# Hybrid layer: dilated window attention, state-space scan, normalised output projection

A Trainium2 kernel in Tile, and a series of changes to it. Each change is traced through the code, then its result is given.

The first phase projects the input with fp32r matmuls split into high and low parts, runs the convolution and state-space scan, and stores intermediates in DRAM tiles. The second phase walks 8 head pairs, 3 dilations, 4 blocks and 2 halves in one software-pipelined loop. Each trip writes `scores` for step i, `transposes` for step i-2 and `values` for step i-3, and the `at` actions follow that last step. Pool combines the previous pair's three dilations with softmax weights that went through `d_st` and `d_wd`; a tail then multiplies both branches by the output weights, adds residuals and normalises. `manual_schedule` fixes the written order on the listed engines, and Tile supplies semaphores and hands each slot on when the earlier tile's accesses are done.

## The inputs

The reference program's inputs, by name, type and shape:

~~~text
x: float32 [1, 2048, 1024]
w_in: float32 [1, 1024, 6672]
conv_w: float32 [1, 4, 1536]
conv_b: float32 [1, 1536]
dt_bias: float32 [1, 16]
a_log: float32 [1, 16]
d_skip: float32 [1, 16]
att_norm_g: float32 [1, 1024]
ssm_norm_g: float32 [1, 1024]
w_out: float32 [1, 2048, 1024]
ln_g: float32 [1, 1024]
ln_b: float32 [1, 1024]
~~~

## The kernel

This version passes the check below. Parts that the changes do not touch are left out, as marked.

~~~python
from contextlib import ExitStack
import numpy as np
import concourse.bass as bass
import concourse.tile as tile
from concourse import mybir
from concourse._compat import with_exitstack
F32 = mybir.dt.float32
F32R = mybir.dt.float32r
AF = mybir.ActivationFunctionType
OP = mybir.AluOpType
PSUM = bass.MemoryType.PSUM
DRAM = bass.MemoryType.DRAM
S = 2048
D = 1024
NR = 16
NJ = 128
BIG = 1.0e30
EPS = 1e-5
RR = [4 * (r % 4) + r // 4 for r in range(NR)]
OPTS = dict(schedule_with_timeline_sim=True)
ALPHA = float(np.float32(2.0 ** 0.25))
@with_exitstack
def hybrid_layer(ctx, tc, xb, xc, w52, wv, wdt, convw, convb, dtb, alog, dskp, gcol, wout,
                 lng, lnb, tabs, cst, out):
    nc = tc.nc
    def dap(t, off, ap):
        return bass.AP(tensor=t.tensor, offset=t.offset + off, ap=ap)
    ORDER = [*range(8, 16), *range(8)]
    consts = ctx.enter_context(tc.tile_pool(name="consts", bufs=1))
    dram = ctx.enter_context(tc.tile_pool(name="scr", bufs=1, space=DRAM))
    def dtile(name, shape):
        return dram.tile(shape, F32, name=name, tag=name)
# ... lines 33 to 49 left out
    ident = consts.tile([128, 128], F32, name="ident")
    one = consts.tile([128, 1], F32, name="one")
    nc.gpsimd.memset(one, 1.0)
    epst = consts.tile([128, 1], F32, name="epst")
    nc.gpsimd.memset(epst, EPS)
    gc = consts.tile([128, 16], F32, name="gc")
    LEFT = ("B11", "T1", "B21", "T2", "B22", "T4", "T3")
    with ExitStack() as c1:
        pp = c1.enter_context(tc.tile_pool(name="pp", bufs=5, space=PSUM))
        ss = c1.enter_context(tc.tile_pool(name="ss", bufs=3, space=PSUM))
        tp = c1.enter_context(tc.tile_pool(name="tp", bufs=1, reuse_waits="tile"))
        T = {}
        def home(nm, x, dt=F32R):
            return tp.tile([128, 4, 512], dt, name=f"T{nm}{x}")
        wp = c1.enter_context(tc.tile_pool(name="wp", bufs=1, reuse_waits="tile"))
        ev = c1.enter_context(tc.tile_pool(name="ev", bufs=6, reuse_waits="tile"))
        late = c1.enter_context(tc.tile_pool(name="late", bufs=1))
        sd, H = None, None
        later, count = {}, [0]
        def after(n, f):
            later.setdefault(count[0] + n, []).append(f)
        def flush():
            while later.get(count[0]):
                later[count[0]].pop(0)()
            count[0] += 1
        class Tokens:
# ... lines 76 to 83 left out
            def tiles(self):
                self.r["X"] = [wp.tile([128, 512], F32, name="wr", bufs=7) for _ in range(4)]
            BLOCK = {"R11": 0, "R12": 1, "R21": 2, "R22": 3}
            def load(self, nm, queue, ks=(0, 1, 2, 3), n=4):
                src = xb[self.p, self.BLOCK[nm]]
                few = nm == "R12" and not self.wide
# ... lines 90 to 95 left out
                for k in ks[::n]:
                    t = self.r["X"][k] if few else self.r[nm][:, k:k + n].rearrange("p k t -> p (k t)")
                    queue.dma_start(t, src[:, 512 * k:512 * (k + n)])
            def at(self, nm, s):
                return self.r["X"][s.start] if nm == "X" else self.r[nm][:, s]
            def minus(self, o, a, b, ks, place=None):
# ... lines 102 to 108 left out
            def split(self, nm, src, ks):
                if ks[0] == 0:
                    T[nm] = [home(nm, x) for x in "hl"]
                for s in self.cut(ks, (src,)):
                    h, l, r = T[nm][0][:, s], T[nm][1][:, s], self.at(src, s)
                    if src == "X":
                        h, l = h[:, 0], l[:, 0]
                    nc.scalar.copy(h, r)
                    nc.vector.tensor_tensor(l, r, h.bitcast(F32), op=OP.subtract)
            @staticmethod
            def cut(ks, names):
                n = 1 if "X" in names else 2
                return [slice(k, k + min(n, len(ks))) for k in ks[::n]]
            STEPS = {"B11": ("split", "B11", "R11"), "T1r": ("minus", "T1", "X", "R11", ("B22", "l")),
# ... lines 123 to 133 left out
        def column_load(q, ct0, ct1, queue, part=False):
            def load(nm, ct, h):
                q[nm] = wp.tile([128, 4, 128], F32, name="wr", bufs=7)
                queue.dma_start(q[nm], w52[ct][:, 4 * h:4 * h + 4, :])
            def first():
                if not part:
                    q["S1"] = wp.tile([128, 4, 128], F32, name="wr", bufs=7)
                load("A11", ct0, 0)
            steps = [first, lambda: load("A12", ct0, 1), lambda: load("A22", ct1, 1)]
            return steps if part else steps + [lambda: load("A21", ct1, 0)]
        def wide_load(q, s, pool):
            def load(nm, queue, ks=(0, 1, 2, 3)):
                ci, kh = int(nm[1]) - 1, int(nm[2]) - 1
                if ks[0] == 0:
                    q[nm] = pool.tile([128, 4, 256], F32, name=nm) if nm != "A12" else wp.tile([128, 4, 256], F32, name="w4")
                a, b = ks[0], ks[-1] + 1
                queue.dma_start(q[nm][:, a:b].rearrange("p k c -> p (k c)"), wv[s, ci, kh][:, 256 * a:256 * b])
            q["S1"] = pool.tile([128, 4, 256], F32, name="S1")
            return load
        class Slots:
            def __init__(self, wide):
                self.wide, self.t, self.two = wide, {}, {}
            def __getitem__(self, i):
                if i not in self.t:
                    if self.wide:
                        self.t[i] = wp.tile([128, 2, 4, 256], F32R, name="w", bufs=3)
                    elif i == 4:
                        self.t[i] = wp.tile([128, 2, 4, 128], F32R, name="w4")
                    else:
                        j, x = (i // 2, i % 2) if i < 4 else (2, i - 5)
                        if j not in self.two:
                            self.two[j] = wp.tile([128, 2, 2, 4, 128], F32R, name="w", bufs=3)
                        self.t[i] = self.two[j][:, x]
                return self.t[i]
        SUMS = (1, 3, 4, 6)
# ... lines 169 to 177 left out
            def sums():
                tt("S1", "A21", "A22", OP.add)
                tt("A21", "A11", "A21")
            def third():
                tt("A12", "A12", "A11")
                two(3, "A11")
# ... lines 184 to 196 left out
        def wide_reload(W, s):
            def step(i):
                nc.gpsimd.dma_start(W[i].rearrange("p a k c -> p (a k c)"), d_wv[s, i])
            return [lambda i=i: step(i) for i in range(7)]
        def keep(ps):
            e = ev.tile([128, 512], F32, name="ev")
            nc.scalar.copy(e, ps)
            return e
        def products(W, fin, to=None):
# ... lines 206 to 221 left out
            pa, pd, pc, pb = [pp.tile([128, 512], F32, name="pp") for _ in range(4)]
# ... lines 223 to 244 left out
        def wide_products(W, fin, ramp=False, more=lambda nm: None):
# ... lines 246 to 257 left out
            def put(ci, q, a, e, op=OP.add):
                for b in range(2):
                    nc.vector.tensor_tensor(e[b], a[b], e[b], op=op)
                    after(1, lambda b=b: fin(ci, q, b, e[b]))
            both = lambda ps: [keep(x) for x in ps]
            t = [pp.tile([128, 512], F32, name="pp") for _ in range(4)]
            pa, pc = t[0::2], t[1::2]
            def first():
                p5.extend(both(mm(pc, 1)))
                more("T1")
                flush()
            def second():
                put(0, 0, mm([ss.tile([128, 512], F32, name="ss") for _ in range(2)], 2), p1)
                more("B21")
                flush()
# ... lines 273 to 285 left out
            pd = [ss.tile([128, 512], F32, name="ss") for _ in range(2)]
# ... lines 287 to 293 left out
        def fin_v(s, p):
            def f(ci, q, b, e):
                for x in range(2):
                    nc.sync.dma_start(dap(d_v[0], 4 * (8 * p + 4 * q + 2 * b + x) * D + 512 * s + 256 * ci,
                                          [[64 * D, 32], [D, 4], [1, 256]]), e[:, 256 * x:256 * x + 256])
            return f
        def steps_of(p, pool, wd):
            banks = {0: pp.tile([128, 512], F32, name="pp")}
            e = pool.tile([128, 512], F32, name="de")
            def sums(nm):
                c, a, x = {"B11": (0, 0, 0), "T1": (1, 0, None), "B21": (0, 1, 1), "B22": (1, 1, 2)}[nm]
                if c not in banks:
                    banks[c] = ss.tile([128, 512], F32, name="ss")
# ... lines 307 to 313 left out
            def turn():
                ps = ss.tile([128, 512], F32, name="ss")
                for r in range(4):
                    nc.tensor.transpose(ps[:, 96 * r:96 * r + 96], e[0:96, r * NJ:r * NJ + NJ], ident[0:96, 0:96])
                y = pool.tile([128, 3, 4, 32], F32, name="dt4")
# ... lines 319 to 324 left out
            return sums, turn
        def split_w(e, hf, raw, t):
            g = gc[:, e:e + 1]
            nc.scalar.activation(t[:, 0], raw, AF.Copy, scale=g)
            nc.vector.scalar_tensor_tensor(t[:, 1], raw, g, t[:, 0].bitcast(F32), op0=OP.mult, op1=OP.subtract)
            after(2, lambda: nc.gpsimd.dma_start(d_wo[e][:, :, hf * 512:hf * 512 + 512], t.bitcast(F32)))
        def wout_load(pool, j):
            e, hf = j // 2, j % 2
            raw = pool.tile([128, 512], F32, name="woraw", bufs=3)
            nc.scalar.dma_start(raw, wout[e * 128:e * 128 + 128, hf * 512:hf * 512 + 512])
            after(3, lambda: split_w(e, hf, raw, pool.tile([128, 2, 512], F32R, name="wot", bufs=4)))
        def fin_z(p, i):
            def f(ci, q, e):
                nc.scalar.activation(e, e, AF.Silu)
                s = 512 * (2 * p + q)
                nc.sync.dma_start(d_za[i + ci][:, s:s + 512], e)
            return f
        def fin_qk(p, i, to):
            def f(ci, q, e):
                s = 512 * (2 * p + q)
                nc.sync.dma_start(to[i + ci][:, s:s + 512], e)
            return f
        def fin_zs(p, i):
            t = cp.tile([128, 16, 2, 8, 8], F32, name="ez", bufs=1)
# ... lines 349 to 356 left out
        def fin_u(i):
            def f(ci, q, e):
                nc.sync.dma_start(d_cu[i + ci][:, q], e)
            return f
        def conv_tile(i, U):
            u = cp.tile([128, 19, NJ], F32, name="U", bufs=2)
# ... lines 363 to 367 left out
        def conv_fin(i, U):
            def f(ci, q, e):
                nc.vector.tensor_copy(U[ci][:, 1 + q, 1:NJ], U[ci][:, 17 + q, 0:NJ - 1])
                if (ci, q) in ((1, 0), (0, 1)):
                    for n, g in conv_steps(U[ci], i + ci):
                        after(n + (3 if i == 10 else 5) * ci, g)
            return f
        def conv_steps(U, i):
            acc, out = {}, []
            def first(c):
                acc[c] = ss.tile([128, 512], F32, name="ss")
                nc.scalar.activation(acc[c], U[:, 4 * c:4 * c + 4, :].rearrange("p s j -> p (s j)"), AF.Copy,
                                     scale=cw[:, i, 0:1])
            def tap(c, j):
                nc.vector.scalar_tensor_tensor(acc[c], U[:, 4 * c + j:4 * c + j + 4, :].rearrange("p s j -> p (s j)"),
                                               cw[:, i, j:j + 1], acc[c], op0=OP.mult, op1=OP.add)
            def last(c):
                if c == 0:
                    out.append(cp.tile([128, 16, NR, 8], F32, name="co", bufs=1))
# ... lines 387 to 407 left out
        def decays(dp):
            nonlocal cs
            ones = dp.tile([128, 128], F32, name="ones")
            nc.gpsimd.memset(ones, 1.0)
            dtbt = dp.tile([128, 16], F32, name="dtbt")
            nc.sync.dma_start(dtbt, dtb)
            al = dp.tile([128, 16], F32, name="al")
# ... lines 415 to 417 left out
            xr = dp.tile([128, 16, 16], F32, name="xr")
# ... lines 419 to 422 left out
            u = dp.tile([128, 16, 16], F32, name="u")
            nc.scalar.activation(u, xr, AF.Abs)
            nc.scalar.activation(u, u, AF.Exp, scale=-1.0)
            z = dp.tile([128, 16, 16], F32, name="z")
# ... lines 427 to 430 left out
            z2 = dp.tile([128, 16, 16], F32, name="z2")
            nc.vector.tensor_tensor(z2, z, z, op=OP.mult)
            h = dp.tile([128, 16, 16], F32, name="h")
# ... lines 434 to 445 left out
            adt = dp.tile([128, 16, 16], F32, name="adt")
            nc.vector.tensor_tensor(adt, dts, bb(al), op=OP.mult)
            yield
            pc = ss.tile([128, 512], F32, name="ss")
# ... lines 450 to 452 left out
            cs = late.tile([128, 16, 16], F32, name="wdr")
# ... lines 454 to 458 left out
            pt2 = ss.tile([128, 512], F32, name="ss")
# ... lines 460 to 462 left out
            cst2 = dp.tile([128, 2, 128], F32, name="cst2")
            nc.vector.tensor_copy(cst2, pt2[:, 0:256].rearrange("p (i l) -> p i l", l=128))
            nc.sync.dma_start(dap(d_cs, 0, [[128, 128], [128 * 128, 2], [1, 128]]), cst2)
        def copy_v(s, b):
            o = (b % 4 * 512 + b // 4 * 16) * D + 512 * s
            nc.gpsimd.dma_start(dap(d_v[1], b * 128 * D + 512 * s, [[16 * D, 8], [D, 16], [1, 512]]),
                                dap(d_v[0], o, [[64 * D, 8], [D, 16], [1, 512]]))
# ... lines 470 to 472 left out
        def ssd_load(n, g):
            A = dict(n=n, g=g)
            A["xs"] = xs = sd.tile([128, 4, 128], F32, name="xs", bufs=3)
            nc.scalar.dma_start(xs, d_xs[g][n])
            A["bc"] = bc = sd.tile([128, 2, 128], F32, name="bc", bufs=3)
            nc.scalar.dma_start(bc, d_bc[g][:, n])
            return A
        def ssd_decay(A):
            n, g = A["n"], A["g"]
            A["csb"] = csb = sd.tile([128, 8, 128], F32, name="csb", bufs=1)
            nc.scalar.dma_start(csb, dap(d_cs, (n * 16 + g * 8) * 128, [[0, 128], [128, 8], [1, 128]]))
        def ssd1(A):
            n, g, xs, bc, csb = [A[k] for k in ("n", "g", "xs", "bc", "csb")]
            px = ss.tile([128, 512], F32, name="ss")
            for c in range(4):
                nc.tensor.transpose(px[:, c * 128:(c + 1) * 128], xs[:, c, :], ident)
            A["xdt"] = xdt = sd.tile([128, 512], F32, name="xdt")
            nc.vector.tensor_tensor(h64(xdt), h64(px), b64(dts, n, g), op=OP.mult)
            A["pb"] = pb = ss.tile([128, 512], F32, name="ss")
            nc.tensor.transpose(pb[:, 0:128], bc[:, 0, :], ident)
            nc.tensor.matmul(pb[:, 128:256], bc[:, 0, :], bc[:, 1, :], start=True, stop=True)
            if n < 15:
                A["bs"] = bs = [sd.tile([128, 128], F32R, name=f"bs{p}", bufs=b) for p, b in (("h", 2), ("l", 1))]
                nc.scalar.copy(bs[0], pb[:, 0:128])
                A["xde"] = xde = sd.tile([128, 512], F32, name="xde")
                nc.gpsimd.tensor_tensor(h64(xde), h64(xdt), b64(een, n, g), op=OP.mult)
            A["mt"] = mt = sd.tile([128, 8, 128], F32, name="mt")
# ... lines 500 to 502 left out
        def ssd2(A):
# ... lines 504 to 509 left out
            if n < 15:
                A["xds"] = xds = [sd.tile([128, 512], F32R, name=f"xde{p}") for p in "hl"]
                nc.scalar.copy(xds[0], A["xde"])
                nc.gpsimd.tensor_tensor(xds[1], A["xde"], xds[0].bitcast(F32), op=OP.subtract)
            if n:
                A["e2"] = e2 = sd.tile([128, 4, 128], F32, name="e2")
# ... lines 516 to 518 left out
        def ssd3(A):
            g = A["g"]
            A["xd"] = xd = sd.tile([128, 4, 128], F32, name="xd")
            A["zt"] = zt = sd.tile([128, 2, 4, 64], F32, name="zt", bufs=1)
            nc.scalar.dma_start(zt, d_zs[g][A["n"]])
        def ssd4(A):
            n, g, xdt, mt, xd = [A[k] for k in ("n", "g", "xdt", "mt", "xd")]
            if n:
                po = ss.tile([128, 512], F32, name="ss")
# ... lines 528 to 534 left out
            pd = ss.tile([128, 512], F32, name="ss")
# ... lines 536 to 544 left out
        def ssd5(A):
            n, g, xd, zt = [A[k] for k in ("n", "g", "xd", "zt")]
            if n < 15:
                bs, xds = A["bs"], A["xds"]
                pst = ss.tile([128, 512], F32, name="ss")
# ... lines 550 to 572 left out
        def ssd_plan():
            nonlocal sd, H
            cps.close()
            sd = c1.enter_context(tc.tile_pool(name="sd", bufs=1, side="right", reuse_waits="tile"))
            H = [sd.tile([128, 512], F32, name=f"H{g}") for g in range(2)]
            def load(i):
                SSD[i] = ssd_load(*units[i])
# ... lines 580 to 585 left out
        def keep_wide(s):
            return lambda i, t: nc.sync.dma_start(d_wv[s, i], t.rearrange("p a k c -> p (a k c)").bitcast(F32))
        def keep_sums(u):
            def f(i, t):
                if u is not None and i in SUMS:
                    nc.sync.dma_start(d_wc[u, i], t.rearrange("p a k c -> p (a k c)").bitcast(F32))
            return f
        def ask(m, n, queue):
            if m + n >= len(jobs):
                return
# ... lines 596 to 627 left out
        MORE = {0: {n: (n,) for n in ("B11", "T1", "B21", "B22")}, 11: {n: (n,) for n in ("B11", "T1", "B21", "B22")}}
        E = mybir.EngineType
        cps, sub = ExitStack(), ExitStack()
        cp = cps.enter_context(tc.tile_pool(name="cpa", bufs=1, side="right", reuse_waits="tile"))
        with tc.manual_schedule(engines={E.PE, E.DVE, E.Activation, E.Pool}):
            tok = Tokens(0, ("T3", "h"))
            Q[0] = {}
            vr = sub.enter_context(tc.tile_pool(name="vr", bufs=1, side="right", reuse_waits="tile"))
# ... lines 636 to 649 left out
            wdraw = vr.tile([128, 8, 16], F32, name="wd")
            nc.sync.dma_start(wdraw, wdt)
            wdr = late.tile([128, 8, 32], F32R, name="wdr")
# ... lines 653 to 663 left out
            tri = late.tile([128, 128], F32, name="tri")
            nc.sync.dma_start(tri, cst[:, 128:256])
            cw = late.tile([128, 12, 4], F32, name="cw")
            nc.sync.dma_start(cw, convw)
            cb = late.tile([128, 12], F32, name="cb")
            nc.sync.dma_start(cb, convb)
            dsk = late.tile([128, 8], F32, name="dsk")
            nc.sync.dma_start(dsk, dskp)
            dts = late.tile([128, 16, 16], F32, name="dts")
            cs = None
            een = late.tile([128, 15, 16], F32, name="een")
            dec = late.tile([128, 15, 16], F32, name="dec")
# ... lines 676 to 688 left out
            for m, (ph, (kind, i)) in enumerate(jobs):
# ... lines 690 to 736 left out
                if m == 0:
                    sub.close()
                    wo = sub.enter_context(tc.tile_pool(name="wo", bufs=1, side="right", reuse_waits="tile"))
                if m == 10:
                    sub.close()
                    cps.close()
                    vr = sub.enter_context(tc.tile_pool(name="vr2", bufs=1, side="right", reuse_waits="tile"))
                if m == 12:
                    sub.close()
                    cp = cps.enter_context(tc.tile_pool(name="cpb", bufs=1, side="right", reuse_waits="tile"))
            while any(later.values()):
                flush()
    with ExitStack() as c2:
        qk = [c2.enter_context(tc.tile_pool(name=f"qk{i}", bufs=1, side="right", reuse_waits="tile")) for i in range(2)]
        stp = c2.enter_context(tc.tile_pool(name="stp", bufs=2, side="right", reuse_waits="tile"))
        cm_ = c2.enter_context(tc.tile_pool(name="cm", bufs=1, side="right", reuse_waits="tile"))
        psN = c2.enter_context(tc.tile_pool(name="psN", bufs=1, space=PSUM, reuse_waits="tile"))
        io = c2.enter_context(tc.tile_pool(name="io", bufs=1, reuse_waits="tile"))
        psS = c2.enter_context(tc.tile_pool(name="psS", bufs=4, space=PSUM, reuse_waits="tile"))
        psT = c2.enter_context(tc.tile_pool(name="psT", bufs=2, space=PSUM, reuse_waits="tile"))
        f2 = lambda a: a.rearrange("p r j -> p (r j)")
        f4 = lambda a: a.rearrange("p a b j -> p (a b j)")
        def load_pair(pr):
            A = {"pr": pr, "num": [], "tab": {}, "v": {}, "vs": {}}
            A["st"] = stp.tile([128, 192], F32, name="st")
            return A
        def load_x(A, x):
            t = qk[A["pr"] % 2].tile([128, NR, NJ], F32, name=x)
            nc.gpsimd.dma_start(f2(t), (d_q if x == "q" else d_k)[A["pr"]])
            A[x] = {0: t} if x == "q" else t
        def load_tab(A, d, queue=nc.sync):
            pr = A["pr"]
            tb = A["tab"][d] = io.tile([128, 2, (128, 320, 320)[d]], F32, name=f"tb{d}", bufs=1)
            c0 = (0, 128, 448)[d]
            queue.dma_start(tb, tabs[2 * pr:2 * pr + 2, :, c0:c0 + tb.shape[2]].rearrange("h p c -> p h c"))
        def load_v(A, x, d):
            o, t, c0 = int(x == "vs"), io.tile([128, 16, 128], F32, name=x, bufs=3), A["pr"] * 128
            A[x][d] = t
            if d == 0:
                for j in range(4):
                    nc.gpsimd.dma_start(t[j:128:4], dap(d_v[0], j * D + c0, [[64 * D, 32], [4 * D, 16], [1, 128]]))
            else:
                nc.gpsimd.dma_start(t[:, 0:16 - o], dap(d_v[d % 2], 64 * o * D + c0,
                                                        [[D, 128], [128 * D, 16 - o], [1, 128]]))
# ... lines 781 to 789 left out
        def first(d, qd, b):
            return d == 0 or qd == 0 and (d == 1 or b == 0)
        def permute(A, d):
            src, t = A["q"][0], io.tile([128, 16, 128], F32, name="ex", bufs=3)
            A["q"][d] = t
            for i in range(4):
                if d == 1:
                    for a in range(2):
                        nc.gpsimd.tensor_copy(
                            t.rearrange("p (n b) (a s j) -> p b a n s j", b=4, a=2, s=4)[:, i, a],
                            src.rearrange("p (b s) (n a j) -> p b a n s j", b=4, n=4, a=2)[:, i, a])
                else:
                    nc.gpsimd.tensor_copy(
                        t.rearrange("p n (a r j) -> p n a r j", a=2, j=4)[:, 4 * i:4 * i + 4],
                        src.rearrange("p r (n a j) -> p n a r j", a=2, j=4)[:, 4 * i:4 * i + 4])
        def cols(d, qd, half, i):
            w = 128 if first(d, qd, 2 * i + half) else 192
            return slice(384 - w, 384) if i else slice(0, w)
# ... lines 808 to 816 left out
        def scores(A, d, qd, half):
            P = io.tile([128, 2, 512], F32, name="P", bufs=3)
            tab = A["tab"][d]
            sp = [psS.tile([128, 512], F32, name="S") for h in range(2)]
# ... lines 821 to 842 left out
        def warm(A):
            ps = psT.tile([128, 512], F32, name="T")
            x = A["k"]
            for n in range(2):
                nc.tensor.matmul(ps, x[:, 0, :], x[:, 4:8, :].rearrange("p r j -> p (r j)"), start=True, stop=True)
        def transposes(d, qd, half, P):
            tp = psT.tile([128, 2, 2, 128], F32, name="T")
# ... lines 850 to 852 left out
            pt = io.tile([128, 2, 2, 128], F32, name="PT", bufs=4)
# ... lines 854 to 857 left out
            tc_ = psT.tile([128, 2, 2, 128], F32, name="T")
            for h in range(2):
                nc.tensor.transpose(tc_[:, 0, h], P[:, h, 128:256], ident)
            pc = io.tile([128, 2, 128], F32, name="PC", bufs=2)
# ... lines 862 to 864 left out
        def values(A, d, qd, half, pts):
            pt, pc = pts
            if half == 0:
                if qd == 0:
                    A["num"].append(cm_.tile([128, NR, NJ], F32, name="num", bufs=6))
                A["N"] = [psN.tile([128, 512], F32, name=f"N{i}") for i in range(2)]
# ... lines 871 to 873 left out
            def mm(o, l, r, start):
                nc.tensor.matmul(o, l, r, start=start, stop=True, skip_group_check=True)
            for i in range(2):
# ... lines 877 to 881 left out
                for a in range(2):
                    for h in range(2):
                        w = (v, vs)[a != i][:, m - (a == i == 0 or a != i), 64 * h:64 * h + 64]
                        mm(out(i, h, 64 * a, 64 * a + 64), w, pt[:, h, i, 64 * a:64 * a + 64], half == 0 and a == 0)
            for a in range(2):
                for i in range(2):
                    m, rows = at(2 * i + half), slice(64 * i, 64 * i + 64)
                    if first(d, qd, 2 * i + half):
                        continue
                    for h in range(2):
                        w = v[rows, m - i] if a == i else vs[rows, m - 2 * i]
                        mm(out(i, h, 64 * a, 64 * a + 64), w[:, 64 * h:64 * h + 64],
                           pc[rows, h, 64 * a:64 * a + 64], False)
            if half == 1:
                for i in range(2):
                    nm = A["N"][i][:, 0:256]
                    if d == 0:
                        copy = nc.vector.tensor_copy if i else nc.scalar.copy
                        copy(f2(num[:, 4 * qd + 2 * i:4 * qd + 2 * i + 2, :]), nm)
                    elif d == 1:
                        o = num.rearrange("p (b s) (n a j) -> p n b a s j", b=4, a=2, j=16)[:, qd, 2 * i:2 * i + 2]
                        nc.scalar.copy(o, nm.rearrange("p (b a s j) -> p b a s j", b=2, a=2, s=4))
                    else:
                        j = 8 * (4 * qd + 2 * i)
                        nc.scalar.copy(num[:, :, j:j + 16].rearrange("p r (n j) -> p n r j", j=4),
                                       nm.rearrange("p (n r j) -> p n r j", r=16, j=4))
        def statistics(A, part):
            pr, st, dst = A["pr"], A["st"], d_st[A["pr"]]
            w = (128, 64)[part]
            ps = psT.tile([128, 512], F32, name="T")
            nc.tensor.transpose(ps[0:w, 0:128], st[:, 128 * part:128 * part + w], ident)
            t = cm_.tile([128, 128], F32, name="sT", bufs=1)
            rows, j = ((slice(64, 128), 16), (slice(0, 64), 4))[part]
            if part == 0:
                nc.scalar.copy(t[0:64], ps[0:64, 0:128])
            nc.scalar.copy(t[rows].rearrange("p (r a j) -> p a r j", a=2, j=j),
                           ps[rows, 0:128].rearrange("p (a r j) -> p a r j", a=2, j=j))
            if part == 0:
                nc.sync.dma_start(dap(dst, 0, [[128, 64], [1, 128]]), t[0:64])
                for n in range(4):
                    nc.sync.dma_start(dap(dst, 4 * S + 32 * n, [[512, 16], [128, 4], [1, 32]]),
                                      t[64 + 16 * n:80 + 16 * n].rearrange("b (s j) -> b s j", j=32))
            else:
                for kh in range(4):
                    nc.sync.dma_start(dap(dst, (8 + kh) * S, [[8, 16], [128, 16], [1, 8]]),
                                      t[16 * kh:16 * kh + 16].rearrange("b (r j) -> b r j", j=8))
        def gather(A):
            cm = A["cm"] = cm_.tile([128, 3, 2, 32], F32, name="cm")
            (nc.sync if A["pr"] == 7 else nc.gpsimd).dma_start(cm, dap(d_st[A["pr"]], 0, [[32, 128], [2 * S, 6], [1, 32]]))
        def weights(A, part):
            m_, s_ = A["cm"][:, :, 0], A["cm"][:, :, 1]
            if part == 0:
                mm = A["mm"] = cm_.tile([128, 32], F32, name="mm")
                nc.vector.tensor_tensor(mm, m_[:, 0], m_[:, 1], op=OP.min)
                nc.vector.tensor_tensor(mm, mm, m_[:, 2], op=OP.min)
                nc.vector.tensor_tensor(m_, mm[:, None, :].to_broadcast([128, 3, 32]), m_, op=OP.subtract)
            mm = A["mm"]
            if part == 1:
                nc.scalar.activation(m_, m_, AF.Exp)
                nc.vector.tensor_tensor(s_, s_, m_, op=OP.mult)
                nc.vector.tensor_tensor(mm, s_[:, 0], s_[:, 1], op=OP.add)
                nc.vector.tensor_tensor(mm, mm, s_[:, 2], op=OP.add)
            if part == 2:
                nc.vector.reciprocal(mm, mm)
                nc.vector.tensor_tensor(m_, m_, mm[:, None, :].to_broadcast([128, 3, 32]), op=OP.mult)
                nc.sync.dma_start(dap(d_wd[A["pr"]], 0, [[32, 128], [2 * S, 3], [1, 32]]), m_)
        def broadcast(A, d):
            wb = A["w", d] = cm_.tile([128, NR, NJ], F32, name="wb", bufs=3)
            if d and A["pr"] < 7:
                nc.vector.memset(wb[:, 0, 0:1], 0.0)
            for h in range(2):
                nc.sync.dma_start(f2(wb[64 * h:64 * h + 64]), dap(d_wd[A["pr"]], (d * 2 + h) * S, [[0, 64], [1, S]]))
        def load_z(A):
            A["zt"] = cm_.tile([128, NR, NJ], F32, name="wb", bufs=3)
            nc.sync.dma_start(f2(A["zt"]), d_za[A["pr"]])
        def keep_u(A, queue):
            queue.dma_start(dap(d_ua, A["pr"] * 128, [[7 * 128, 128], [128 * 7 * 128, 16], [1, 128]]),
                            A["u"].rearrange("p (n t) -> p n t", t=128))
        def combine(A, k):
            pr = A["pr"]
            last = pr == 7
            eng = nc.vector if last else nc.gpsimd
            pv = lambda a: a.rearrange("p r (n j) -> p r n j", j=8)
            pu = lambda a: a.rearrange("p (n r j) -> p r n j", r=NR, j=8)
            if k in (0, 1, 3):
                d = k - k // 2
                if last:
                    broadcast(A, d)
                wb = A["wb"] = A.pop(("w", d))
                eng.tensor_tensor(wb, A["num"][d], wb, op=OP.mult)
                if k == 0:
                    A["acc"] = wb
            elif k < 5:
                eng.tensor_tensor(A["wb"], A["wb"], A["acc"], op=OP.add)
                A["acc"] = A["wb"]
            elif last:
                for i in range(4):
                    u7.append(io.tile([128, 2, 2, 128], F32, name="PT", bufs=4).rearrange("p a b t -> p (a b) t"))
                    eng.tensor_tensor(u7[i].rearrange("p n (r j) -> p r n j", j=8), pv(A["acc"])[:, :, 4 * i:4 * i + 4],
                                      pv(zt7)[:, :, 4 * i:4 * i + 4], op=OP.mult)
            else:
                zt = A["zt"]
                u = f2(cm_.tile([128, NR, NJ], F32, name="wb", bufs=3))
                eng.tensor_tensor(pu(u), pv(A["acc"]), pv(zt), op=OP.mult)
                A["u"] = u
                if pr == 6:
                    keep_u(A, nc.gpsimd)
        ring = {"ex": (io, 3), "v": (io, 3), "vs": (io, 3), "num": (cm_, 6), "wb": (cm_, 3)}
        ring.update({f"{x}_{i}": (qk[i], 1) for x in "qk" for i in range(2)})
        W, SP, u7, free, os_ = {}, {}, [], [], []
        def big(name, dt=F32R):
            pool, n = ring[name]
            return f2(pool.tile([128, NR, NJ], dt, name=name.split("_")[0], bufs=n))
        def load_w(e, hf, name=None):
            if name:
                W[e] = big(name).rearrange("p (a c) -> p a c", a=2)
            s = slice(0, D) if hf is None else slice(hf * 512, hf * 512 + 512)
            nc.gpsimd.dma_start(W[e][:, :, s], d_wo[e][:, :, s])
        def row():
            return f2(io.tile([128, 2, 512], F32, name="P", bufs=3))
        def part(t, a):
            return t[:, a * D:a * D + D].rearrange("p (c t) -> p c t", t=128)
        def fetch_raw(n, br, u=None):
            u = raw[n, br] = (row() if u is None else u).rearrange("p (c t) -> p c t", t=128)
            queue = nc.gpsimd if (n, br) in ((0, 0), (1, 0)) else nc.sync
            if br:
                for g in range(2):
                    queue.dma_start(u[:, 4 * g:4 * g + 4], d_us[g][n])
            else:
                queue.dma_start(u[:, 0:7], d_ua[n])
        def split(n, br, cs=slice(0, 8), parts=(0, 1)):
            if (n, br) not in SP:
                SP[n, br] = free.pop(0)
            u, t = raw[n, br], SP[n, br]
            if not br and cs.stop == 8:
                nc.vector.tensor_copy(u[:, 7, :], u7[n // 4][:, n % 4])
            if 0 in parts:
                nc.scalar.copy(part(t, 0)[:, cs], u[:, cs])
            if 1 in parts:
                (nc.gpsimd if (n, br) == (0, 1) else nc.vector).tensor_tensor(
                    part(t, 1)[:, cs], u[:, cs], part(t, 0)[:, cs].bitcast(F32), op=OP.subtract)
        def squares(n, br):
            u = raw.pop((n, br))
            nc.scalar.activation(u, u, AF.Square)
            tbs.append(tbs.pop(0))
            sr[n, br] = f2(io.tile([128, 2, 128], F32, name=tbs[0], bufs=1))[:, 0:128]
            nc.vector.tensor_reduce(sr[n, br], u.rearrange("p c t -> p t c"), axis=mybir.AxisListType.X, op=OP.add)
        def residual(n):
            o = O[n] = os_[n // 2][:, n % 2 * D:n % 2 * D + D] if n < 4 else O.pop(n - 4)
            (nc.gpsimd if n < 2 else nc.scalar if n < 4 else nc.sync).dma_start(o, xc[n * 128:(n + 1) * 128, :])
        def scaled(n):
            nc.scalar.activation(O[n], O[n], AF.Copy, scale=ALPHA)
# ... lines 1034 to 1036 left out
        def product(n, br, hf):
            t = SP[n, br]
            uh, ul = part(t, 0), part(t, 1)
            s = slice(hf * 512, hf * 512 + 512)
            name, pool = banks[0]
            banks.append(banks.pop(0))
            ps = pool.tile([128, 512], F32, name=name)
            for e in range(8):
# ... lines 1045 to 1047 left out
                nc.tensor.matmul(ps, ul[:, e, :], wh, start=False, stop=(e == 7))
            if hf:
                free.append(SP.pop((n, br)))
                return ps
            pns.append(pns.pop(0))
            pn = psN.tile([128, 512], F32, name=pns[0])
            nc.tensor.matmul(pn[:, 0:1], sr.pop((n, br)), one, start=True, stop=True)
# ... lines 1055 to 1057 left out
            return ps
        def add(n, br, hf, ps):
            r, o = small[:, 8 * n + br:8 * n + br + 1], O[n][:, hf * 512:hf * 512 + 512]
            nc.vector.scalar_tensor_tensor(o, ps, r, o, op0=OP.mult, op1=OP.add)
# ... lines 1062 to 1083 left out
        O = {}
        pairs = {}
        STEPS = {(0, 0, 0): (None, "v", 0, 2), (0, 0, 1): (None, "vs", 0, 2), (1, 0, 0): (0, "q", 1),
                 (1, 1, 0): (1, "k", 1), (1, 2, 0): (2, "v", 1, 0), (1, 3, 0): (3, None, 0), (2, 0, 0): (None, "v", 1, 1),
                 (2, 1, 0): (4, "vs", 1, 1), (2, 2, 0): (5, None, 0)}
        LOADS = {(0, 0, 0): ((8, None, "k_0"),), (1, 0, 1): ((9, None, "q_0"),), (1, 1, 0): ((10, None, "ex"),),
                 (1, 2, 0): ((11, None, "vs"),), (1, 2, 1): ((12, 0, "q_1"),), (1, 3, 0): ((13, 0, "v"),),
                 (2, 0, 0): ((14, 0, "v"), (15, 0, "vs")), (2, 2, 0): ((12, 1, None), (13, 1, None)),
                 (2, 2, 1): ((14, 1, None), (15, 1, None))}
        todo = [(pr, d, qd, half) for pr in range(8) for d in range(3) for qd in range(4) for half in range(2)]
        pts = {}
        TA = 2
        E = mybir.EngineType
        with tc.manual_schedule(engines={E.PE, E.DVE, E.Activation, E.Pool, E.SP}):
            for i in range(len(todo) + TA + 1):
                if i < len(todo):
                    pr, d, qd, half = todo[i]
                    if i == 0:
                        pairs[0] = load_pair(0)
                        load_tab(pairs[0], 0, nc.gpsimd)
                        load_x(pairs[0], "q")
                        load_x(pairs[0], "k")
                        for k in range(3):
                            if k:
                                load_tab(pairs[0], k, nc.gpsimd)
                            load_v(pairs[0], "v", k)
                            if k:
                                load_v(pairs[0], "vs", k)
                        permute(pairs[0], 1)
                    if (d, qd, half) == (0, 0, 0):
                        permute(pairs[pr], 2)
                    pts[i] = scores(pairs[pr], d, qd, half)
                    if i < 4:
                        warm(pairs[0])
                if 0 <= i - TA < len(todo):
                    pr, d, qd, half = todo[i - TA]
                    pts[i - TA] = transposes(d, qd, half, pts[i - TA])
                if i > TA:
                    pr, d, qd, half = todo[i - TA - 1]
                    values(pairs[pr], d, qd, half, pts.pop(i - TA - 1))
                    if (d, qd, half) == (1, 3, 1):
                        statistics(pairs[pr], 0)
                    if (d, qd, half) == (2, 3, 1):
                        statistics(pairs[pr], 1)
                        gather(pairs[pr])
                    at = d, qd, half
                    if pr and at in ((0, 2, 1), (0, 3, 0), (0, 3, 1)):
                        weights(pairs[pr - 1], 2 * qd + half - 5)
                    if at == (0, 0, 0) and pr < 7:
                        pairs[pr + 1] = load_pair(pr + 1)
                    if at == (0, 0, 0) and pr:
                        if pr > 1:
                            keep_u(pairs[pr - 2], nc.sync)
                        load_tab(pairs[pr], 1)
                    if pr and at == (0, 3, 0):
                        load_tab(pairs[pr], 2)
                    if pr and at in ((0, 3, 1), (1, 1, 0), (1, 2, 1)):
                        broadcast(pairs[pr - 1], d + (at == (1, 2, 1)))
                    if pr < 7 and at == (1, 1, 1):
                        load_tab(pairs[pr + 1], 0)
                    if pr and at == (2, 0, 0):
                        load_z(pairs[pr - 1])
                    if pr == 7 and at in ((2, 0, 1), (2, 1, 0)):
                        split(0, 1, slice(4 * qd, 4 * qd + 4), (0,))
                    if pr == 7 and at == (2, 1, 0):
                        split(0, 1, parts=(1,))
                    if at in STEPS:
                        k, x, nx, *dd = STEPS[at]
                        if pr == 7 and k is None and d == 0:
                            x = None
                        if pr and k is not None:
                            combine(pairs[pr - 1], k)
                        if x and pr + nx < 8 and (pr or nx):
                            if dd:
                                load_v(pairs[pr + nx], x, dd[0])
                            else:
                                load_x(pairs[pr + nx], x)
                    if pr == 7 and at in ((1, 0, 0), (1, 0, 1)):
                        load_v(pairs[7], ("v", "vs")[half], 2)
                    if at == (2, 2, 0) and pr < 7:
                        permute(pairs[pr + 1], 1)
                    if pr < 7:
                        continue
                    for e, hf, name in LOADS.get(at, ()):
                        load_w(e, hf, name)
                    if at == (2, 3, 0):
                        os_.append(big("k_1", F32))
                        for n in range(2):
                            residual(n)
                    if at == (2, 0, 0):
                        zt7 = cm_.tile([128, NR, NJ], F32, name="num", bufs=6)
                        nc.gpsimd.dma_start(f2(zt7), d_za[7])
                        X = big("ex", F32)
                        for j in range(2):
                            fetch_raw(j, 1, X[:, j * D:j * D + D])
                        free += [big("num"), big("num")]
        with tc.manual_schedule(engines={E.PE, E.DVE, E.Activation, E.Pool}):
            A = pairs[7]
            small = stp.tile([128, 192], F32, name="st")
            os_.append(X)
            free.append(big("ex"))
            fetch_raw(2, 1)
            squares(0, 1)
            split(1, 1)
            squares(1, 1)
            ops = [(n, 1) for n in range(4)] + [(n, 0) for n in range(4)]
            ops += [(n, br) for n in range(4, 16) for br in (1, 0)]
            items = [(4 * j + k, hf) for j in range(2) for k, hf in
                     ((0, 0), (1, 0), (2, 0), (0, 1), (1, 1), (2, 1), (3, 0), (3, 1))]
            items += [(k, hf) for k in range(8, 32) for hf in range(2)]
            splits = {0: 2, 3: 3, 5: 5, 7: 6, 11: 7, 12: 8, 13: 9}
            splits.update({2 * k - 5: k for k in range(10, 32)})
            adds = []
            for i, (k, hf) in enumerate(items):
                n, br = ops[k]
                ps = product(n, br, hf)
                adds.append((n, br, hf, ps))
                if i == 2:
                    for j in range(2):
# ... lines 1203 to 1205 left out
                    for j in range(3):
                        combine(A, j)
                    load_w(0, 0, "num")
                    fetch_raw(3, 1)
                    residual(2)
                    residual(3)
                if i > 4:
                    while adds:
                        add(*adds.pop(0))
                if br == 0 and hf:
                    norm(n)
                if i in splits:
                    j = splits[i]
                    split(*ops[j])
                    if i == 0:
                        for n in range(3):
                            weights(A, n)
# ... lines 1223 to 1225 left out
                    if j >= 7 and j + 1 < 32 and ops[j + 1][1]:
                        residual(ops[j + 1][0])
                        scaled(ops[j + 1][0])
                if i == 3:
# ... lines 1230 to 1236 left out
                if i == 4:
                    for e, name in enumerate(("num", "vs", "v", "wb", "num", "wb", "num")):
                        load_w(1 + e, 0, name)
                        if e == 2:
                            fetch_raw(1, 0)
# ... lines 1242 to 1256 left out
    def fill(lo, qpos, kpos, dil):
        steps = qpos - kpos
        ok = (steps >= 0) & (steps <= 128)
        for h in range(16):
            t[h, :, lo:lo + steps.shape[1]] = np.where(ok, np.float32(-8.0) * slopes[h] * (steps * dil).astype(np.float32),
                                                       np.float32(-8.0 * BIG))
# ... lines 1263 to 1272 left out
def _consts():
    c = np.zeros((128, 256), np.float32)
    p = np.arange(128)
    tl = 16 * (p % 8) + np.array(RR)[p // 8]
    c[:, 0:128] = np.eye(128)
    c[:, 128:256] = tl[:, None] <= tl[None, :]
    return c
def _arrays(x, w_in, conv_w, conv_b, dt_bias, a_log, d_skip, att_norm_g, ssm_norm_g, w_out, ln_g, ln_b):
    A = {}
# ... lines 1282 to 1301 left out
def kernel(**inputs):
# ... lines 1303 to 1306 left out
    args = [nc.dram_tensor(n, a.shape, mybir.dt.from_np(a.dtype), kind="ExternalInput").ap()
            for n, a in arrays.items()]
    args.append(nc.dram_tensor("out_0_dram", (S, D), F32, kind="ExternalOutput").ap())
# ... lines 1310 to 1315 left out
~~~

## The check

Each version is built for the chip and then run in the instruction-level simulator with its race detector on. The run must end, and the outputs must be finite and agree with the reference within bounds. A version can fail by a data race (a PSUM bank conflict among them), a semaphore race, a deadlock, NaN or inf, wrong values, a read of memory that it has not written, or a refusal by the build. The simulator fills memory that was never written with NaN and refuses most reads of bytes that still belong to an earlier tile. Tile gives a tile its slot at its first write; tiles of one tag take their slots in the order in which the code first writes them, while other ready work may be reordered; a deadlock over slots is found when the kernel is built.

## Change 1, to the kernel above

~~~diff
--- before.py
+++ after.py
@@ -951,9 +951,6 @@
                 nc.vector.memset(wb[:, 0, 0:1], 0.0)
             for h in range(2):
                 nc.sync.dma_start(f2(wb[64 * h:64 * h + 64]), dap(d_wd[A["pr"]], (d * 2 + h) * S, [[0, 64], [1, S]]))
-        def load_z(A):
-            A["zt"] = cm_.tile([128, NR, NJ], F32, name="wb", bufs=3)
-            nc.sync.dma_start(f2(A["zt"]), d_za[A["pr"]])
         def keep_u(A, queue):
             queue.dma_start(dap(d_ua, A["pr"] * 128, [[7 * 128, 128], [128 * 7 * 128, 16], [1, 128]]),
                             A["u"].rearrange("p (n t) -> p n t", t=128))
@@ -980,7 +977,8 @@
                     eng.tensor_tensor(u7[i].rearrange("p n (r j) -> p r n j", j=8), pv(A["acc"])[:, :, 4 * i:4 * i + 4],
                                       pv(zt7)[:, :, 4 * i:4 * i + 4], op=OP.mult)
             else:
-                zt = A["zt"]
+                zt = cm_.tile([128, NR, NJ], F32, name="wb", bufs=3)
+                nc.sync.dma_start(f2(zt), d_za[pr])
                 u = f2(cm_.tile([128, NR, NJ], F32, name="wb", bufs=3))
                 eng.tensor_tensor(pu(u), pv(A["acc"]), pv(zt), op=OP.mult)
                 A["u"] = u
@@ -1131,18 +1129,14 @@
                         weights(pairs[pr - 1], 2 * qd + half - 5)
                     if at == (0, 0, 0) and pr < 7:
                         pairs[pr + 1] = load_pair(pr + 1)
-                    if at == (0, 0, 0) and pr:
                         if pr > 1:
                             keep_u(pairs[pr - 2], nc.sync)
-                        load_tab(pairs[pr], 1)
                     if pr and at == (0, 3, 0):
                         load_tab(pairs[pr], 2)
                     if pr and at in ((0, 3, 1), (1, 1, 0), (1, 2, 1)):
                         broadcast(pairs[pr - 1], d + (at == (1, 2, 1)))
-                    if pr < 7 and at == (1, 1, 1):
-                        load_tab(pairs[pr + 1], 0)
-                    if pr and at == (2, 0, 0):
-                        load_z(pairs[pr - 1])
+                    if pr < 7 and at in ((1, 1, 1), (2, 1, 0)):
+                        load_tab(pairs[pr + 1], d - 1)
                     if pr == 7 and at in ((2, 0, 1), (2, 1, 0)):
                         split(0, 1, slice(4 * qd, 4 * qd + 4), (0,))
                     if pr == 7 and at == (2, 1, 0):
~~~

The change moves the `zt` load from `load_z` into `combine`, loads each later pair's `tb1` during the previous pair at `(2, 1, 0)`, and places the `keep_u` call under the `pr < 7` branch. Two things are to be checked: whether `tb1` is refilled only after the current pair's last `d == 1` scores, and whether `d_ua` receives every pair's `u` before `fetch_raw` reads it.

Each pair has 24 steps. `scores` of step s is written in trip 24·pr + s, and that step's `at` comes three trips later. At `(2, 1, 0)`, s = 18, `load_tab(pairs[pr + 1], d - 1)` with d = 2 fills `tb1` in trip 24·pr + 21. The current pair's `d == 1` scores end in trip 24·pr + 15 and the next pair's begin in 24·pr + 32. `tb1` has one slot, and the DMA takes it after those scores release it. Pair 7 is served from pr = 6, so this place holds.

`d_ua` has seven 128-wide blocks per row, for pairs 0 to 6, and `keep_u` fills block `A["pr"]`. Its call now stands under `if at == (0, 0, 0) and pr < 7:` and `if pr > 1:`, so pr runs from 2 to 6 and `pairs[pr - 2]` from 0 to 4. Pair 6 is stored in `combine` under `if pr == 6:`. Pair 5's turn was pr = 7, which the branch excludes.

Block 5 is therefore never written. `queue.dma_start(u[:, 0:7], d_ua[n])` reads all seven blocks, so one in seven is NaN. A chip would read stale HBM there.

Verdict: it produces NaN or inf.

Result: the version produced NaN or inf.

~~~text
NonfiniteError: d_ua_111 has 16384 nan elements, 14.285714285714285%
~~~

## Change 2, to the kernel above

~~~diff
--- before.py
+++ after.py
@@ -927,7 +927,7 @@
                                       t[16 * kh:16 * kh + 16].rearrange("b (r j) -> b r j", j=8))
         def gather(A):
             cm = A["cm"] = cm_.tile([128, 3, 2, 32], F32, name="cm")
-            (nc.sync if A["pr"] == 7 else nc.gpsimd).dma_start(cm, dap(d_st[A["pr"]], 0, [[32, 128], [2 * S, 6], [1, 32]]))
+            nc.gpsimd.dma_start(cm, dap(d_st[A["pr"]], 0, [[32, 128], [2 * S, 6], [1, 32]]))
         def weights(A, part):
             m_, s_ = A["cm"][:, :, 0], A["cm"][:, :, 1]
             if part == 0:
@@ -984,19 +984,17 @@
                 u = f2(cm_.tile([128, NR, NJ], F32, name="wb", bufs=3))
                 eng.tensor_tensor(pu(u), pv(A["acc"]), pv(zt), op=OP.mult)
                 A["u"] = u
-                if pr == 6:
-                    keep_u(A, nc.gpsimd)
         ring = {"ex": (io, 3), "v": (io, 3), "vs": (io, 3), "num": (cm_, 6), "wb": (cm_, 3)}
         ring.update({f"{x}_{i}": (qk[i], 1) for x in "qk" for i in range(2)})
         W, SP, u7, free, os_ = {}, {}, [], [], []
         def big(name, dt=F32R):
             pool, n = ring[name]
             return f2(pool.tile([128, NR, NJ], dt, name=name.split("_")[0], bufs=n))
-        def load_w(e, hf, name=None):
+        def load_w(e, hf, name=None, queue=nc.gpsimd):
             if name:
                 W[e] = big(name).rearrange("p (a c) -> p a c", a=2)
             s = slice(0, D) if hf is None else slice(hf * 512, hf * 512 + 512)
-            nc.gpsimd.dma_start(W[e][:, :, s], d_wo[e][:, :, s])
+            queue.dma_start(W[e][:, :, s], d_wo[e][:, :, s])
         def row():
             return f2(io.tile([128, 2, 512], F32, name="P", bufs=3))
         def part(t, a):
@@ -1028,7 +1026,7 @@
             nc.vector.tensor_reduce(sr[n, br], u.rearrange("p c t -> p t c"), axis=mybir.AxisListType.X, op=OP.add)
         def residual(n):
             o = O[n] = os_[n // 2][:, n % 2 * D:n % 2 * D + D] if n < 4 else O.pop(n - 4)
-            (nc.gpsimd if n < 2 else nc.scalar if n < 4 else nc.sync).dma_start(o, xc[n * 128:(n + 1) * 128, :])
+            (nc.scalar if 1 < n < 4 else nc.sync).dma_start(o, xc[n * 128:(n + 1) * 128, :])
         def scaled(n):
             nc.scalar.activation(O[n], O[n], AF.Copy, scale=ALPHA)
         raw, sr, tbs = {}, {}, ["tb1", "tb2"]
@@ -1086,10 +1084,9 @@
         STEPS = {(0, 0, 0): (None, "v", 0, 2), (0, 0, 1): (None, "vs", 0, 2), (1, 0, 0): (0, "q", 1),
                  (1, 1, 0): (1, "k", 1), (1, 2, 0): (2, "v", 1, 0), (1, 3, 0): (3, None, 0), (2, 0, 0): (None, "v", 1, 1),
                  (2, 1, 0): (4, "vs", 1, 1), (2, 2, 0): (5, None, 0)}
-        LOADS = {(0, 0, 0): ((8, None, "k_0"),), (1, 0, 1): ((9, None, "q_0"),), (1, 1, 0): ((10, None, "ex"),),
-                 (1, 2, 0): ((11, None, "vs"),), (1, 2, 1): ((12, 0, "q_1"),), (1, 3, 0): ((13, 0, "v"),),
-                 (2, 0, 0): ((14, 0, "v"), (15, 0, "vs")), (2, 2, 0): ((12, 1, None), (13, 1, None)),
-                 (2, 2, 1): ((14, 1, None), (15, 1, None))}
+        LOADS = {(1, 0, 0): ((8, None, "k_0"),), (1, 1, 0): ((9, None, "q_0"),), (1, 2, 0): ((10, None, "ex"),),
+                 (1, 3, 0): ((11, None, "vs"),), (2, 0, 0): ((12, 0, "q_1"), (13, 0, "v")), (2, 1, 0): ((14, 0, "v"),),
+                 (2, 1, 1): ((15, 0, "vs"),)}
         todo = [(pr, d, qd, half) for pr in range(8) for d in range(3) for qd in range(4) for half in range(2)]
         pts = {}
         TA = 2
@@ -1124,8 +1121,17 @@
                     if (d, qd, half) == (1, 3, 1):
                         statistics(pairs[pr], 0)
                     if (d, qd, half) == (2, 3, 1):
+                        if pr < 7:
+                            load_tab(pairs[pr + 1], 1)
                         statistics(pairs[pr], 1)
                         gather(pairs[pr])
+                        if pr == 7:
+                            for e in range(12, 16):
+                                load_w(e, 1)
+                            os_.append(big("k_1", F32))
+                            for n in range(2):
+                                residual(n)
+                            keep_u(pairs[6], nc.sync)
                     at = d, qd, half
                     if pr and at in ((0, 2, 1), (0, 3, 0), (0, 3, 1)):
                         weights(pairs[pr - 1], 2 * qd + half - 5)
@@ -1134,7 +1140,6 @@
                     if at == (0, 0, 0) and pr:
                         if pr > 1:
                             keep_u(pairs[pr - 2], nc.sync)
-                        load_tab(pairs[pr], 1)
                     if pr and at == (0, 3, 0):
                         load_tab(pairs[pr], 2)
                     if pr and at in ((0, 3, 1), (1, 1, 0), (1, 2, 1)):
@@ -1149,8 +1154,6 @@
                         split(0, 1, parts=(1,))
                     if at in STEPS:
                         k, x, nx, *dd = STEPS[at]
-                        if pr == 7 and k is None and d == 0:
-                            x = None
                         if pr and k is not None:
                             combine(pairs[pr - 1], k)
                         if x and pr + nx < 8 and (pr or nx):
@@ -1158,18 +1161,12 @@
                                 load_v(pairs[pr + nx], x, dd[0])
                             else:
                                 load_x(pairs[pr + nx], x)
-                    if pr == 7 and at in ((1, 0, 0), (1, 0, 1)):
-                        load_v(pairs[7], ("v", "vs")[half], 2)
                     if at == (2, 2, 0) and pr < 7:
                         permute(pairs[pr + 1], 1)
                     if pr < 7:
                         continue
                     for e, hf, name in LOADS.get(at, ()):
                         load_w(e, hf, name)
-                    if at == (2, 3, 0):
-                        os_.append(big("k_1", F32))
-                        for n in range(2):
-                            residual(n)
                     if at == (2, 0, 0):
                         zt7 = cm_.tile([128, NR, NJ], F32, name="num", bufs=6)
                         nc.gpsimd.dma_start(f2(zt7), d_za[7])
~~~

The change retimes the `LOADS`, `load_v` and `tb1` loads, puts `gather` on the Pool queue, and issues the first residuals and pair 6's `keep_u` on sync at `(2, 3, 1)`. Two things are to be checked: whether each retimed tile's slot is released by work ahead of it in engine order, and whether pair 6's `u` keeps its `wb` slot until `keep_u` has stored it.

Pair 7's `scores` of step s fall in trip 168 + s, its `at` in 171 + s. `k_0` and `q_0` load in trips 179 and 181; pair 6's scores ended at 167. `ex` for `W[10]` (183) is the third of three slots beside pair 7's two permuted tiles. `W[11]` (185) takes the third `vs` slot, and `W[15]` (190) the d = 1 tile's, last read in trip 186. `W[13]` (187) and `W[14]` (189) take the `v` slots of d = 0 and d = 1, last read in trips 178 and 186. Pair 7's d = 2 `v` (171) follows pair 6's last `values` (170). `q_1` (187) follows the d = 0 scores (175), `k_1` (194) the last scores (191). `tb1` loads in trip 24·pr + 26, between scores ending at +15 and starting at +32. `gather` waits for `d_st` stores written ahead of it.

Pair 6's k = 5 multiply in trip 191 releases its last weight tile and `zt`, leaving two of three `wb` slots free. `u` still has `keep_u` as an accessor in trip 194, so its slot stays held until that read. The tail's first two broadcasts take the free slots, and `d_ua` is read only in the tail, after this store.

Verdict: it passes the check.

Result: the version passed the check.

## Change 3, on top of change 2

~~~diff
--- before.py
+++ after.py
@@ -1167,6 +1167,10 @@
                         continue
                     for e, hf, name in LOADS.get(at, ()):
                         load_w(e, hf, name)
+                    if at == (2, 3, 0):
+                        os_.append(big("k_1", F32))
+                        for n in range(2):
+                            residual(n)
                     if at == (2, 0, 0):
                         zt7 = cm_.tile([128, NR, NJ], F32, name="num", bufs=6)
                         nc.gpsimd.dma_start(f2(zt7), d_za[7])
@@ -1174,7 +1178,6 @@
                         for j in range(2):
                             fetch_raw(j, 1, X[:, j * D:j * D + D])
                         free += [big("num"), big("num")]
-        with tc.manual_schedule(engines={E.PE, E.DVE, E.Activation, E.Pool}):
             A = pairs[7]
             small = stp.tile([128, 192], F32, name="st")
             os_.append(X)
~~~

The change adds a `k_1` allocation and two residuals at `(2, 3, 0)`, beside those at `(2, 3, 1)`, and runs the tail inside the main loop's `manual_schedule`, which also orders SP. Two things are to be checked: whether the tail's sync DMAs can run in written order without a circular wait, and whether each `os_` entry that `residual` indexes names a tile that can get its slot.

Among the tail's printed sync DMAs, `weights` part 2 stores `d_wd[7]` at `i == 0` and `broadcast` reads it at `i == 2`. `residual(4)` overwrites `O[0]` at i = 11, after `norm(0)` in the same trip. Each waits for work written ahead of it, so fixing SP's order closes no circle among them.

`os_.append(big("k_1", F32))` now runs at `(2, 3, 0)` and again at `(2, 3, 1)`; call the tiles K1 and K2. Every `residual(0)` and `residual(1)` writes `os_[0]`, K1. `X` becomes `os_[2]`, so `residual(2)` and `residual(3)`, through `os_[n // 2]`, write K2. Tag `k` of pool `qk1` has one slot, and K1 holds it.

`O.pop(n - 4)` gives K1 to `O[4]`, and `scaled(4)` at i = 11 is an Activation instruction on it, so K1 cannot be released earlier. K2's first write is `residual(2)`, a `nc.scalar` DMA at `i == 2`, ahead in Activation's fixed order. `residual(2)` waits for K1's slot, the slot for `scaled(4)`, and `scaled(4)` stands behind `residual(2)`: the build deadlocks.

Verdict: it deadlocks.

Result: the version deadlocked.

~~~text
DeadlockException: Deadlock detected!
Tile k_19779 (needed by I-19917, InstDMACopy from kernel.py::1029) is waiting for a slot of tag 'k' (without tag= or offset=, a tile's tag is its name) of pool 'qk1' (bufs=1); all of that tag's slots are held by k_19744.
Tile num_20003 (needed by I-20004, InstDMACopy from kernel.py::997) is waiting for a slot of tag 'num' (without tag= or offset=, a tile's tag is its name) of pool 'cm' (bufs=6); all of that tag's slots are held by num_19450, num_19469, num_19476, num_19477, num_19912, num_19993.
If the tiles on a line above must be live at the same time, raise bufs= for their tag or give some of them another tag.
  line 1310, in kernel: with tile.TileContext(nc, **OPTS) as tc:
~~~

## Change 4, on top of change 2

~~~diff
--- before.py
+++ after.py
@@ -1183,6 +1183,8 @@
             squares(0, 1)
             split(1, 1)
             squares(1, 1)
+            weights(A, 0)
+            weights(A, 1)
             ops = [(n, 1) for n in range(4)] + [(n, 0) for n in range(4)]
             ops += [(n, br) for n in range(4, 16) for br in (1, 0)]
             items = [(4 * j + k, hf) for j in range(2) for k, hf in
@@ -1214,9 +1216,6 @@
                 if i in splits:
                     j = splits[i]
                     split(*ops[j])
-                    if i == 0:
-                        for n in range(3):
-                            weights(A, n)
                     squares(*ops[j])
                     for m in (j + 2,) if 4 < j < 30 else ():
                         fetch_raw(*ops[m])
~~~

The change calls `weights(A, 0)` and `weights(A, 1)` before the tail's product loop and removes the three-part `weights` loop that ran at `i == 0`. Two things are to be checked: whether `d_wd[7]` holds the normalised weights before `broadcast` reads it, and whether the earlier vector and scalar work can wait for `gather`'s `cm` without blocking anything that `gather` needs.

`weights` has three parts. Part 0 takes the minimum and the differences, and part 1 takes the exponentials, multiplies `s_` by them and sums the products. Only part 2 runs `nc.vector.reciprocal(mm, mm)`, the normalising multiply and the DMA into `d_wd[A["pr"]]`. The main loop calls it for `pairs[pr - 1]`, so its highest pair is 6. For pair 7 the removed loop at `i == 0` made the part 2 call; the two new calls pass 0 and 1.

At `i == 2` the tail runs `combine(A, 0)`. As `last` is true, it calls `broadcast(A, 0)`, whose DMA reads 2048 weights from `d_wd[7]` into 64 partitions per head. Nothing has written that DRAM tile, so every element read is NaN. A chip would scale pair 7's heads by stale HBM bytes.

The second place holds. `statistics(pairs[7], 1)`, its PE transpose, Activation copy and sync stores, and `gather` on Pool are all written in the main loop, ahead of `squares(0, 1)` and both new calls. Vector and Activation can wait for `cm` there, since `gather` depends on none of their later instructions. The missing store alone spoils the output.

Verdict: it produces NaN or inf.

Result: the version produced NaN or inf.

~~~text
NonfiniteError: d_wd7_127 has 131072 nan elements, 100%
~~~

## Change 5, to the kernel above

~~~diff
--- before.py
+++ after.py
@@ -896,8 +896,7 @@
                 for i in range(2):
                     nm = A["N"][i][:, 0:256]
                     if d == 0:
-                        copy = nc.vector.tensor_copy if i else nc.scalar.copy
-                        copy(f2(num[:, 4 * qd + 2 * i:4 * qd + 2 * i + 2, :]), nm)
+                        nc.scalar.copy(f2(num[:, 4 * qd + 2 * i:4 * qd + 2 * i + 2, :]), nm)
                     elif d == 1:
                         o = num.rearrange("p (b s) (n a j) -> p n b a s j", b=4, a=2, j=16)[:, qd, 2 * i:2 * i + 2]
                         nc.scalar.copy(o, nm.rearrange("p (b a s j) -> p b a s j", b=2, a=2, s=4))
~~~

The change copies both `N0` and `N1` into `num` on the Scalar engine for `d == 0`, where `N1` was copied on the Vector engine before. Two things are to be checked: whether each `N1` copy, in Activation's fixed order, waits only for work that needs no later Activation instruction, and whether `N1` is fully read before the next `values` matmuls overwrite its bank.

For `d == 0`, `first` returns True, so the `pc` loop of `values` skips every block. The matmuls into `N1` read only `pt` and the value tiles. `transposes` runs at step i-2 and `values` at step i-3, so a block's `pt` was written one trip earlier; the value loads were queued in earlier trips. All matmuls into `N1` stand on PE ahead of both copies. The `num` slot is taken by the `N0` copy, already on Activation and just before the `N1` copy. So the `N1` copy waits only for work written ahead of it, none of which needs a later Activation instruction.

`psN` has `bufs=1` and two names, so `N0` and `N1` have one 2 KiB bank each. New tiles are made at the next `half == 0`, and their first matmuls come one trip after the copy. Tile gives them the slot only when the old tile's accesses, the Activation read included, have completed, so PE cannot write the bank during the read.

Each copy fills two of the 16 rows of `num`, `4 * qd + 2 * i` and the next; the eight copies are disjoint and cover all of it in fp32.

Verdict: it passes the check.

Result: the version passed the check.
